# A change to a kernel

A Trainium2 kernel in raw Bass. Each change is traced through the code before it is run; then its result is given, and at the end why.

## The inputs

From the reference program:

~~~python
D_MODEL = 1024
BATCH = 1
SEQ = 256
DEPTH = 2
N_A = DEPTH // 2
N_B = DEPTH - N_A
Q_BLOCK = 128
RMS_EPS = 1e-6
FOX_HEADS = 16
FOX_HEAD_DIM = D_MODEL // FOX_HEADS
FOX_WIDTH = FOX_HEADS * FOX_HEAD_DIM
MLA_HEADS = 16
MLA_NOPE = 64
MLA_ROPE = 32
MLA_V = 64
KV_RANK = 4 * MLA_V
Q_RANK = 12 * MLA_V
ROPE_THETA = 10000.0
D_FF = ((8 * D_MODEL // 3 + 255) // 256) * 256
DEPTH_2 = 1
CHUNK = 64
N_MEM = 256
EPS = 1e-6
SB_HEADS = 8
SB_HEAD_DIM = 64
SB_WIDTH = SB_HEADS * SB_HEAD_DIM
SB_Q_BLOCK = 128
GDN_HEADS = 4
GDN_HEAD_DIM = 128
GDN_WIDTH = GDN_HEADS * GDN_HEAD_DIM
CONV_WIDTH = 4
X_HEADS = 4
X_HEAD_DIM = D_MODEL // X_HEADS
PEER_HEADS = 8
PEER_KEYS = 128
PEER_EXPERTS = PEER_KEYS * PEER_KEYS
PEER_TOPK = 16
PEER_QDIM = 256
PEER_TOKEN_BLOCK = 128
IN_SPLIT_SIZES = (SB_WIDTH, SB_WIDTH, SB_WIDTH, GDN_WIDTH, GDN_WIDTH, GDN_WIDTH, GDN_WIDTH,
                  GDN_HEADS, GDN_HEADS, D_MODEL, D_MODEL)
_drawn_inputs = setup_inputs
def setup_inputs(seed=0):
    out = dict(first_inputs(seed))
    for name, value in second_inputs(seed + 1).items():
        if name != "x":
            out[name + "_2"] = value
    return out
def setup_inputs(seed=0):
    import zlib
    import numpy as np
    out = dict(_drawn_inputs(seed))
    spreads = {}
    factors = {'kv_norm': 4.293,
     'ckv_norm': 3.917,
     'cq_norm': 5.163,
     'gdn_norm_g_2': 4.373,
     'g_cross_2': 6.994,
     'g_mem_2': 6.084,
     'g_final_2': 8.03,
     'g_peer_2': 8.0}
    for name, (base, spread) in spreads.items():
        noise = np.random.default_rng([zlib.crc32(name.encode()), seed]).standard_normal(out[name].shape)
        drawn = base * np.exp(spread * noise) if base else spread * noise
        out[name] = __import__('jax').numpy.asarray(drawn.astype(out[name].dtype))
    for name, factor in factors.items():
        out[name] = (out[name] * factor).astype(out[name].dtype)
    return out
~~~

## The kernel

This version passes the check below. Parts that the changes do not touch are left out, as marked.

~~~python
from contextlib import ExitStack, contextmanager
import numpy as np
import concourse.bass as bass
from concourse import mybir
F32, F32R, U32, I32 = mybir.dt.float32, mybir.dt.float32r, mybir.dt.uint32, mybir.dt.int32
ALU, ACT = mybir.AluOpType, mybir.ActivationFunctionType
AX = mybir.AxisListType.X
ds = bass.ds
P = 128
NT = 2
S = NT * P
D = 1024
KC = D // P
# ... lines 14 to 18 left out
PAIRS = 8
# ... lines 20 to 68 left out
class Tally:
# ... lines 70 to 72 left out
    def add(self, sem, n=1):
        if self.i is None:
            self.base[sem] = self.base.get(sem, 0) + n
        else:
            self.local[sem] = self.local.get(sem, 0) + n
# ... lines 78 to 81 left out
    def next(self, sem, n=1):
        self.add(sem, n)
        return self.due(sem)
    @contextmanager
    def loop(self, label, n):
        key = f"{self.name}:{label}"
        self.per = self.per_iter.get(key, {})
        with self.eng.Fori(0, n) as i:
            self.i = i
            yield i
        found = {s.name: k for s, k in self.local.items()}
        self.per_iter[key] = found
        for s, k in self.local.items():
            self.base[s] = self.base.get(s, 0) + n * k
        self.local, self.i, self.per = {}, None, {}
def program(nc, a, out, per_iter):
    with ExitStack() as ctx:
        def sb(name, shape, dt=F32):
            return ctx.enter_context(nc.sbuf_tensor(name, shape, dt))
        sems = {}
        def sem(name):
            if name not in sems:
                sems[name] = ctx.enter_context(nc.semaphore(name))
            return sems[name]
# ... lines 106 to 113 left out
        ps = ctx.enter_context(nc.psum_tensor("ps", [P, 8, 512], F32))
        CT = sb("CT", [P, NCONST])
        SLOT, SLOTR = zip(*(twin(f"SLOT{s}", [P, 4096]) for s in range(4)))
        H = sb("H", [P, NT, D])
        XS = sb("XS", [P, NT, D])
        XT, XTR = twin("XT", [P, KC, S])
        XT2, XT2R = twin("XT2", [P, KC, S])
        V = sb("V", [P, NT, D])
        OT, OTR = twin("OT", [P, KC, S])
        ROWG = sb("ROWG", [P, D])
        GCOL = sb("GCOL", [P, P])
        WF, WFR = twin("WF", [P, KC, 16])
        SS = sb("SS", [P, 16])
        RS = sb("RS", [P, 16])
        BF = sb("BF", [P, 16])
        SM = sb("SM", [P, 64])
        def const(name, rows=P):
            o, w = _COLS[name]
            return CT[0:rows, o:o + w]
        IDENT = const("ident")
        def arena(off, *shape, parts=P):
            n = int(np.prod(shape))
            v = AR[0:parts, off:off + n]
            assert off + n <= 18200, (off, n)
            if len(shape) == 1:
                return v
            names = "abcde"[:len(shape)]
            return v.rearrange(f"p ({' '.join(names)}) -> p {' '.join(names)}", **{m: k for m, k in zip(names, shape)})
        def halves(off, *shape):
            return view(ARH[:, off:off + int(np.prod(shape))], *shape)
        def view(x, *shape):
            names = "abcde"[:len(shape)]
            return x.rearrange(f"p ({' '.join(names)}) -> p {' '.join(names)}", **{m: k for m, k in zip(names, shape)})
        QT = arena(0, 2, S)
        KT = arena(512, 2, S)
        LG = arena(1024, 2, 512)
# ... lines 150 to 159 stand in the diff
        WPAD = arena(10592, KC, 96)
        KVA = arena(11360, NT, 768)
        CKT = arena(12896, 2, S)
# ... lines 163 to 166 left out
        WGU = halves(0, 2, 2, 2, KC, P)
# ... lines 168 to 218 left out
        POSI = sb("POSI", [P, S], I32)
        full = {r: [sem(f"full_{r}{b}") for b in range(8)] for r in "va"}
        free = {r: [sem(f"free_{r}{b}") for b in range(8)] for r in "va"}
# ... lines 222 to 227 stand in the diff
            shape = list(x.shape)
            names = "abc"[:len(shape) - 1]
            lhs = " ".join(names[:-1]) + f" ({names[-1]} o)"
            return x.rearrange(f"p {lhs} -> p {' '.join(names)} o", o=1).to_broadcast(shape + [n])
        def outer(x, n):
            return x.rearrange("p (o m) -> p o m", o=1).to_broadcast([x.shape[0], n, x.shape[1]])
        def hd(X, t, h):
            return X[:, t, h * P:(h + 1) * P]
# ... lines 236 to 243 left out
        def rows(w, c0, c1):
            return w[:, c0:c1].rearrange("(k p) n -> p k n", p=P)
        x_in, mem_in = a["x"][0].rearrange("(t p) d -> p t d", p=P), a["mem_2"][0].rearrange("(t p) d -> p t d", p=P)
        fw = a["fox_w_in"][0]
# ... lines 248 to 256 left out
        GAINS = [(n_, flat_rows(a[src])) for n_, src in (
# ... lines 258 to 261 left out
        def _(sp):
            T = Tally(sp, "sp", per_iter)
            def fill(s, *pairs, arrival=here):
                sp.wait_ge(used[s], T.due(used[s]))
                for dst, src in pairs:
                    sp.dma_start(dst, src).then_inc(arrival[s], 16)
                T.add(used[s])
            def slot(s, *shape):
                return view(SLOT[s][:, 0:int(np.prod(shape))], *shape)
            def row_gain(src):
                sp.wait_ge(sem("rowg_used"), T.due(sem("rowg_used")))
                sp.dma_start(ROWG[:], src.to_broadcast([P, D])).then_inc(sem("rowg_here"), 16)
                T.add(sem("rowg_used"))
            def qk(q_src, k_src):
                fill(0, (slot(0, q_src.shape[1], q_src.shape[2]), q_src))
                fill(1, (slot(1, k_src.shape[1], k_src.shape[2]), k_src))
            def dyn(w, off, n=P):
                return w[:, ds(off, n)].rearrange("(k p) n -> p k n", p=P)
# ... lines 280 to 290 left out
            sp.dma_start(IDENT, a["consts"][:, 0:P]).then_inc(sem("ident_here"), 16)
            sp.dma_start(H[:], x_in).then_inc(sem("x_here"), 16)
            for name, src in GAINS:
                r0 = g_at[name]
                sp.dma_start(SLOT[0][r0:r0 + src.shape[0], 0:P], src).then_inc(here[0], 16)
            T.add(used[0])
            sp.dma_start(WF[:], rows(fw, 3072, 3088)).then_inc(sem("wf_here"), 16)
            sp.dma_start(BF[:], a["fox_b_f"].to_broadcast([P, 16])).then_inc(sem("wf_here"), 16)
# ... lines 299 to 312 stand in the diff
            fill(1, (slot(1, 4, QR), w_dq[:, 0:4, :]))
            fill(2, (slot(2, 4, QR), w_dq[:, 4:8, :]))
            fill(3, (slot(3, 2, D), w_uv))
            qk(rows(w_uq, 0, 192), w_uk[:, :, 0:P])
            with T.loop("mla", PAIRS - 1) as i:
                qk(dyn(w_uq, i * 192 + 192, 192), w_uk[:, :, ds(i * P + P, P)])
# ... lines 319 to 328 left out
            sp.wait_ge(used[0], T.due(used[0]))
            fill(0, (slot(0, KC, 8), rows(w_in, 3584, 3592)))
            for k_, name in enumerate(("gdn_a_log_2", "gdn_dt_bias_2")):
                sp.dma_start(GSM[:, 4 * k_:4 * k_ + 4], a[name].to_broadcast([P, 4])).then_inc(sem("gsm_here"), 16)
            sp.dma_start(GDNG, a["gdn_norm_g_2"].rearrange("o d -> d o")).then_inc(sem("gsm_here"), 16)
# ... lines 334 to 339 left out
            sp.wait_ge(sem("merged_ready"), 1)
            sp.dma_start(MEM, mem_in).then_inc(sem("mem_here"), 16)
# ... lines 342 to 350 left out
            sp.wait_ge(used[1], T.due(used[1]))
# ... lines 352 to 356 left out
            for t in range(NT):
                sp.wait_ge(sem("result"), t + 1)
                sp.dma_start(y[:, t, :], H[:, t, :]).then_inc(sem("out_done"), 16)
            sp.wait_ge(sem("out_done"), 16 * NT)
        @block.tensor
        def _(pe):
            T = Tally(pe, "pe", per_iter)
            pending = []
            def first(ins):
                if pending:
                    ins.then_inc(pending.pop(0), 1)
            def take(*banks):
                for b in banks:
                    pe.wait_ge(free["v"][b], T.due(free["v"][b]))
                    pe.wait_ge(free["a"][b], T.due(free["a"][b]))
            evacuated = take
            def release(s):
                pending.append(used[s])
            def flush():
                for _ in range(len(pending)):
                    take(7)
                    first(pe.matmul(ps[:, 7, 0:1], const("zero"), CT[:, 0:1], start=True, stop=True))
            def group(outp, pairs):
                pairs = list(pairs)
                for n_, (l, r) in enumerate(pairs):
                    m = pe.matmul(outp, l, r, start=(n_ == 0), stop=(n_ == len(pairs) - 1))
                    if n_ < len(pairs) - 1:
                        first(m)
                return m
            def tr(outp, src):
                return pe.transpose(outp, src, IDENT)
            def slot(s, *shape):
                return view(SLOT[s][:, 0:int(np.prod(shape))], *shape)
# ... lines 390 to 411 left out
            def norm_t(reader="v"):
                turned(H, KC, reader=reader)
                evacuated(0, 1, 2, 3)
            def cols(X, t, k):
                return X[:, k, t * P:(t + 1) * P]
            def row_tile(s, banks, X, n=512, reader="v"):
                pe.wait_ge(here[s], T.next(here[s], 16))
                w = slot(s, KC, n)
                for t in range(NT):
                    take(banks[t])
# ... lines 422 to 427 stand in the diff
                    row_tile(2 + c, (2 * c, 2 * c + 1), X)
            def out_begin(ready):
                pe.wait_ge(here[2], T.next(here[2], 16))
                for t in range(NT):
                    take(6 + t)
                    for k in range(ready):
                        first(pe.matmul(ps[:, 6 + t, :], cols(OT, t, k), slot(2, KC, 512)[:, k, :], start=(k == 0), stop=False))
            def out_end(ready, bank):
                evacuated(bank)
                for t in range(NT):
                    for k in range(ready, KC):
                        m = pe.matmul(ps[:, 6 + t, :], cols(OT, t, k), slot(2, KC, 512)[:, k, :], start=False, stop=(k == KC - 1))
                    m.then_inc(full["v"][6 + t], 1)
                    T.add(free["v"][6 + t])
                release(2)
                row_tile(3, (2, 3), OT)
            def qk_part(s_):
                if s_ == 0:
                    take(0)
                pe.wait_ge(here[s_], T.next(here[s_], 16))
# ... lines 448 to 455 left out
            def flip(hh):
                pe.wait_ge(sem("probs_ready"), T.next(sem("probs_ready")))
                take(3 + hh)
                for n_ in range(3):
                    m = tr(ps[:, 3 + hh, n_ * P:(n_ + 1) * P], PR[:, hh, n_ * P:(n_ + 1) * P])
                    if n_ < 2:
                        first(m)
                m.then_inc(full["a"][3 + hh], 1)
                T.add(free["a"][3 + hh])
            def mix_values(i, hh):
                evacuated(3 + hh)
                if hh == 0:
                    take(5)
                v0, v1 = (V[:, kt, ds((i * 2 + hh) * 64, 64)] for kt in range(2))
                group(ps[:, 5, hh * 64:hh * 64 + 64], [(PT[:, hh, 0:P], v0)])
                m = group(ps[:, 5, P + hh * 64:P + hh * 64 + 64], [(PT[:, hh, P:2 * P], v0), (PT[:, hh, 2 * P:3 * P], v1)])
                if hh == 1:
                    m.then_inc(full["v"][5], 1)
                    T.add(free["v"][5])
            def turn():
                evacuated(5)
                take(2)
                for t in range(NT):
                    m = tr(ps[:, 2, t * P:(t + 1) * P], ON[:, t, :])
                m.then_inc(full["a"][2], 1)
                T.add(free["a"][2])
            def attend(i, turn_before=True):
                flip(0)
                flip(1)
                mix_values(i, 0)
                if turn_before:
                    turn()
                mix_values(i, 1)
            def thirds(l, r):
                return [(l(0), r(0)), (l(0), r(1)), (l(1), r(0))]
            def ffn(l):
# ... lines 492 to 494 left out
                pe.wait_ge(sem("xh_ready"), T.next(sem("xh_ready")))
# ... lines 496 to 523 left out
                pending.append(sem("dn_used1"))
# ... lines 525 to 527 left out
            T.add(free["a"][2])
            pe.wait_ge(here[0], T.next(here[0], 16 * len(GAINS)))
            take(0)
# ... lines 531 to 544 stand in the diff
            group(ps[:, 4, 0:16], [(const("upto"), LF[:, 0, :])])
            m = group(ps[:, 4, 16:32], [(const("upto"), LF[:, 1, :]), (const("ones"), LF[:, 0, :])])
            m.then_inc(full["v"][4], 1)
            T.add(free["v"][4])
            evacuated(4)
            take(5)
            for t in range(NT):
# ... lines 552 to 566 stand in the diff
                    take(1 + hh)
# ... lines 568 to 591 stand in the diff
            take(4)
            group(ps[0:96, 4, 0:S], ((WPAD[:, k, :], XT2[:, k, :]) for k in range(KC))).then_inc(full["a"][4], 1)
            T.add(free["a"][4])
            pe.wait_ge(here[0], T.next(here[0], 16))
            for t in range(NT):
                take(t)
                group(ps[:, t, 0:KVR], ((cols(XT2, t, k), slot(0, KC, 288)[:, k, 0:KVR]) for k in range(KC))).then_inc(full["a"][t], 1)
                T.add(free["a"][t])
            release(0)
            pe.wait_ge(here[1], T.next(here[1], 16))
            pe.wait_ge(here[2], T.next(here[2], 16))
# ... lines 603 to 617 left out
            pe.wait_ge(here[3], T.next(here[3], 16))
            for c in range(2):
                for t in range(NT):
                    b = (4, 5)[t]
                    take(b)
                    group(ps[:, b, :], ((cols(CKT, t, k), slot(3, 2, D)[:, k, 512 * c:512 * c + 512]) for k in range(2))).then_inc(full["v"][b], 1)
# ... lines 624 to 627 left out
            def mla_proj():
                pe.wait_ge(here[0], T.next(here[0], 16))
# ... lines 630 to 635 left out
                pe.wait_ge(here[1], T.next(here[1], 16))
# ... lines 637 to 682 left out
            def sb_sums():
                for hh in range(2):
# ... lines 685 to 690 left out
                    group(o_[:, S:3 * P], [(const("from_"), k_[:, S:3 * P])]).then_inc(full["v"][3 + hh], 1)
                    T.add(free["v"][3 + hh])
            def sb_mix(i):
                take(5)
                for hh in range(2):
                    pe.wait_ge(sem("probs_ready"), T.next(sem("probs_ready")))
# ... lines 697 to 904 left out
                pe.wait_ge(sem("probs_ready"), T.next(sem("probs_ready")))
# ... lines 906 to 999 left out
            pending.append(sem("co_used"))
            tile_turned(1, (1, 2))
            tile_query(1, (1, 2), 7)
            def query(q):
                if q == 0:
                    pe.wait_ge(here[0], T.next(here[0], 16))
                take(4 + q)
                group(ps[:, 4 + q, 0:S], ((PW[:, q, k, :], XT[:, k, :]) for k in range(KC))).then_inc(full["a"][4 + q], 1)
                T.add(free["a"][4 + q])
            def match():
                release(0)
                pe.wait_ge(here[1], T.next(here[1], 16))
# ... lines 1012 to 1044 left out
            for t in range(NT):
                for g in range(4):
                    mix_v(t, g)
                for b in (2 * t, 2 * t + 1):
                    pe.matmul(ps[:, b, 0:1], const("zero"), XT[:, 0, 0:1], start=False, stop=True).then_inc(full["v"][b], 1)
                    T.add(free["v"][b])
        @block.scalar
        def _(act):
# ... lines 1053 to 1055 left out
            def signal(name):
                spare.append(len(spare) % 64)
                act.copy(ASCR[:, spare[-1]:spare[-1] + 1], CT[:, 0:1]).then_inc(sem(name) if isinstance(name, str) else name, 1)
# ... lines 1059 to 1065 left out
            def probs(blocks):
                act.wait_ge(sem("max_ready"), T.next(sem("max_ready")))
                for n_, (dst, src) in blocks:
                    m = act.activation(dst, src, ACT.Exp, bias=SM[:, n_:n_ + 1], accum_out=SM[:, 8 + n_:9 + n_])
                m.then_inc(sem("probs_ready"), 1)
            def two_probs():
                for hh in range(2):
                    probs([(4 * hh + t, (PR[:, hh, c], LG[:, hh, c])) for t, c in enumerate((slice(0, P), slice(P, 3 * P)))])
            def turned_probs():
                for hh in range(2):
                    act.wait_ge(full["a"][3 + hh], T.next(full["a"][3 + hh]))
                    act.copy(PT[:, hh, 0:384], ps[:, 3 + hh, 0:384]).then_inc(free["a"][3 + hh], 1)
            def ot_copy(i, b=2):
                act.wait_ge(full["a"][b], T.next(full["a"][b]))
                act.copy(OT[:, ds(i, 1), :].rearrange("p o s -> p (o s)"), ps[:, b, 0:S]).then_inc(free["a"][b], 1)
            def qk_copy(scale):
                act.wait_ge(full["a"][0], T.next(full["a"][0]))
                act.mul(QT[:, 0, :], ps[:, 0, 0:S], scale)
                act.copy(KT[:, 0, :], ps[:, 0, S:2 * S]).then_inc(free["a"][0], 1)
            def high_gu(b):
                act.wait_ge(raw_here[b], T.next(raw_here[b], 32))
                act.copy(WGU[:, b, 0].rearrange("p g k n -> p (g k n)"), SLOT[b][:, 0:2 * KC * P]).then_inc(sem("high_ready"), 1)
            def high_dn(b):
                act.wait_ge(raw_here[2 + b], T.next(raw_here[2 + b], 16))
                act.wait_ge(sem(f"dn_used{b}"), T.due(sem(f"dn_used{b}")))
                act.copy(WDN[:, b, 0, :], SLOT[2 + b][:, 0:D]).then_inc(sem("high_ready"), 1)
# ... lines 1092 to 1095 left out
            def high_norm(dst, name):
                for g in range(4):
                    act.wait_ge(full["a"][g], T.next(full["a"][g]))
                    for k in (2 * g, 2 * g + 1):
                        m = act.activation(dst[:, k, :], ps[:, g, k % 2 * S:k % 2 * S + S], ACT.Copy, scale=gcol(name, k, 1))
                    m.then_inc(sem("norm_high"), 1)
# ... lines 1102 to 1114 left out
                for b in range(2):
                    gated(b)
            root()
# ... lines 1118 to 1123 stand in the diff
                act.wait_ge(full["a"][0], T.next(full["a"][0]))
                act.copy(QT[64:80, 0, :], IDENT[64:80, ds(h + 64, 1)].to_broadcast([16, S]))
                act.copy(QT[0:16, 1, :], IDENT[0:16, ds(h + 1, 1)].to_broadcast([16, S]))
                act.mul(QT[0:64, 0, :], ps[0:64, 0, 0:S], 0.125)
                act.mul(QT[64:P, 1, :], ps[64:P, 0, 0:S], 0.125).then_inc(free["a"][0], 1)
# ... lines 1129 to 1148 stand in the diff
            act.dma_start(WPAD[:, :, 64:96], rows(a["w_kv_a"], 256, 288)).then_inc(sem("wpad_here"), 16)
            act.wait_ge(sem("angle_ready"), T.next(sem("angle_ready")))
            act.activation(COS[0:96, 0, :], ANG[0:96, 0, :], ACT.Sin)
            act.activation(SIN[0:96, 0, :], ANG[0:96, 1, :], ACT.Sin).then_inc(sem("sin_ready"), 1)
            act.wait_ge(full["a"][4], T.next(full["a"][4]))
            act.copy(KRT[0:96, :], ps[0:96, 4, 0:S]).then_inc(free["a"][4], 1)
            for t in range(NT):
                act.wait_ge(full["a"][t], T.next(full["a"][t]))
                act.copy(KVA[:, t, 0:KVR], ps[:, t, 0:KVR]).then_inc(free["a"][t], 1)
# ... lines 1158 to 1160 left out
            for t in range(NT):
                for c in range(2):
                    b = (2, 3, 6, 7)[2 * t + c]
                    act.wait_ge(full["a"][b], T.next(full["a"][b]))
                    act.copy(KVA[:, t, 384 * c:384 * c + 384], ps[:, b, 0:384]).then_inc(free["a"][b], 1)
            signal("kva_ready")
            root()
            def mla_copy():
                act.wait_ge(full["a"][0], T.next(full["a"][0]))
                act.copy(QRAW[0:96, :, :], view(ps[0:96, 0, :], 2, S)).then_inc(free["a"][0], 1)
                act.wait_ge(full["a"][6], T.next(full["a"][6]))
                act.copy(KT[0:64, :, :], view(ps[0:64, 6, :], 2, S)).then_inc(free["a"][6], 1)
# ... lines 1173 to 1195 left out
            def sb_probs():
                for hh in range(2):
                    act.wait_ge(sem("expo_ready"), T.next(sem("expo_ready")))
                    act.activation(PR[:, hh, 0:384], LG[:, hh, 0:384], ACT.Exp).then_inc(sem("probs_ready"), 1)
# ... lines 1200 to 1217 left out
            for n_, b in enumerate((0, 7, 2, 3, 4, 5)):
                act.wait_ge(full["a"][b], T.next(full["a"][b]))
                act.copy(PRE[:, 2 * n_:2 * n_ + 2, CONV - 1:], view(ps[:, b, :], 2, S)).then_inc(free["a"][b], 1)
# ... lines 1221 to 1242 left out
            for t in range(NT):
                act.wait_ge(full["a"][4 + t], T.next(full["a"][4 + t]))
                act.copy(AT[:, t, :], ps[:, 4 + t, :]).then_inc(free["a"][4 + t], 1)
            signal("at_ready")
            gate_out(3, 1)
            for t in range(NT):
                act.wait_ge(full["a"][6 + t], T.next(full["a"][6 + t]))
                act.copy(QKT[:, t, :], ps[:, 6 + t, :]).then_inc(free["a"][6 + t], 1)
            for lev in range(1, 6):
                for t in range(NT):
                    act.wait_ge(full["a"][t], T.next(full["a"][t]))
                    act.copy(PP[:, t, :], ps[:, t, :]).then_inc(free["a"][t], 1)
# ... lines 1255 to 1257 left out
            for t in range(NT):
                act.wait_ge(full["a"][2 + t], T.next(full["a"][2 + t]))
                act.copy(WT[:, t, :], ps[:, 2 + t, :]).then_inc(free["a"][2 + t], 1)
# ... lines 1261 to 1265 left out
            def cross_copy():
# ... lines 1267 to 1269 left out
                act.copy(KT[:], view(ps[:, 6, :], 2, S)).then_inc(free["a"][6], 1)
            def cross_turned():
                act.wait_ge(full["a"][3], T.next(full["a"][3]))
                act.copy(PT[:, 0, :], ps[:, 3, :]).then_inc(free["a"][3], 1)
            def cross_out(i):
                act.wait_ge(full["a"][5], T.next(full["a"][5]))
                act.copy(OT[:, ds(i * 2, 2), :], view(ps[:, 5, :], 2, S)).then_inc(free["a"][5], 1)
# ... lines 1277 to 1294 left out
            def query_copy(q):
                act.wait_ge(full["a"][4 + q], T.next(full["a"][4 + q]))
                act.copy(QP[:, q, :], ps[:, 4 + q, 0:S]).then_inc(free["a"][4 + q], 1)
# ... lines 1298 to 1303 left out
            def diagonals(t, g):
                act.wait_ge(sem("av_ready"), T.next(sem("av_ready")))
                for j in range(4 * g, 4 * g + 4):
                    act.activation(DIAG[:, j, :], IDENT, ACT.Copy, scale=AV[:, t, j:j + 1]).then_inc(sem("diag_ready"), 1)
# ... lines 1308 to 1313 left out
            for t in range(NT):
                root_of(t)
                for q in range(2):
                    act.wait_ge(full["a"][4 + q], T.next(full["a"][4 + q]))
                    act.copy(QP[:, q, t * P:(t + 1) * P], ps[:, 4 + q, 0:P]).then_inc(free["a"][4 + q], 1)
# ... lines 1319 to 1326 left out
            weigh(1, between=lambda: root_of(0))
            root_of(1)
        @block.gpsimd
        def _(pool):
            T = Tally(pool, "pool", per_iter)
            pool.memset(QT[64:P, 0, :], 0.0)
# ... lines 1333 to 1338 stand in the diff
                for j in range(RING):
                    if j == LATE and first:
                        pool.wait_ge(sem("co_used"), 1)
                    pool.wait_ge(ring_used[j], T.next(ring_used[j]))
                    pool.indirect_dma_start(PAIR[j], None, pairs, bass.IndirectOffsetOnAxis(IX[:, t, j:j + 1], 0)).then_inc(gathered[j], 16)
# ... lines 1344 to 1347 left out
        def _(dve):
            T = Tally(dve, "dve", per_iter)
            chain = sem("dve_chain")
            TT, TS, STT = dve.tensor_tensor, dve.tensor_scalar, dve.scalar_tensor_tensor
            def settled(*banks):
                for b in banks:
                    dve.wait_ge(free["v"][b], T.due(free["v"][b]))
# ... lines 1355 to 1381 left out
            def gained(X, name, n_chunks, banks=(0, 1, 2, 3), X2=None, name2=None):
                for g in range(n_chunks // 2):
                    b = banks[g % len(banks)]
                    dve.wait_ge(full["v"][b], T.next(full["v"][b]))
                    src = view(ps[:, b, :], 2, S)
                    if X2 is not None:
                        TT(X2[:, 2 * g:2 * g + 2, :], src, inner(gcol(name2, 2 * g, 2), S), ALU.mult)
                    TT(X[:, 2 * g:2 * g + 2, :], src, inner(gcol(name, 2 * g, 2), S), ALU.mult).then_inc(free["v"][b], 1)
                    T.add(free["v"][b])
            def norm(name, X=None, X2=None, name2=None, src=None, squared=True):
                scaled(H if src is None else src, D, squared).then_inc(sem("xs_ready"), 1)
# ... lines 1393 to 1400 left out
            def residual(banks_of=lambda c, t: 2 * c + t, order=None):
                for c in range(2):
                    for t in range(NT):
# ... lines 1404 to 1408 left out
                        settled(b)
# ... lines 1410 to 1412 left out
            def neg_max(hh):
                link_before = [(0, slice(0, P)), (1, slice(P, 3 * P))]
                for t, c in link_before:
# ... lines 1416 to 1426 stand in the diff
                        m = TS(ON[:, t, hh * 64:hh * 64 + 64], ps[:, 5, t * P + hh * 64:t * P + hh * 64 + 64],
                               SM[:, 16 + 4 * hh + t:17 + 4 * hh + t], None, ALU.mult)
                m.then_inc(free["v"][5], 1)
                T.add(free["v"][5])
            def low(out_, x, high):
                return TT(out_, x, high.bitcast(F32), ALU.subtract)
# ... lines 1433 to 1436 left out
            def low_dn(b):
                dve.wait_ge(sem("high_ready"), T.next(sem("high_ready")))
                low(WDN[:, b, 1, :], SLOT[2 + b][:, 0:D], WDN[:, b, 0, :]).then_inc(used[2 + b], 1)
                signal(f"dn_split{b}")
            def gated(b):
# ... lines 1442 to 1446 left out
                low(HT[:, b, 1, :], SG[:, b, :], HT[:, b, 0, :]).then_inc(free["v"][4 + b], 1)
                T.add(free["v"][4 + b])
            def low_norm(dst, high, name):
                for g in range(4):
                    dve.wait_ge(sem("norm_high"), T.next(sem("norm_high")))
                    for k in (2 * g, 2 * g + 1):
                        m = STT(dst[:, k, :], ps[:, g, k % 2 * S:k % 2 * S + S], gcol(name, k, 1), high[:, k, :].bitcast(F32), ALU.mult, ALU.subtract)
                    m.then_inc(free["v"][g], 1)
                    T.add(free["v"][g])
                    settled(g)
                spare.append(34 + len(spare) % 24)
                return dve.tensor_copy(SM[:, spare[-1]:spare[-1] + 1], SM[:, 33:34])
# ... lines 1459 to 1462 left out
            def ffn(l):
                scaled(H, D, squared=True).then_inc(sem("xs_ready"), 1)
                low_norm(XH[:, 1], XH[:, 0], f"ffn{l}").then_inc(sem("xh_ready"), 1)
# ... lines 1466 to 1483 left out
            dve.wait_ge(sem("ident_here"), T.next(sem("ident_here"), 16))
            scaled(H, D).then_inc(sem("xs_ready"), 1)
            dve.wait_ge(full["v"][0], T.next(full["v"][0]))
# ... lines 1487 to 1498 stand in the diff
            dve.wait_ge(chain, T.next(chain))
            signal("logf_ready")
            dve.wait_ge(full["v"][4], T.next(full["v"][4]))
            dve.tensor_copy(CQ[:], view(ps[:, 4, 0:32], NT, 16)).then_inc(free["v"][4], 1)
            T.add(free["v"][4])
            dve.wait_ge(full["v"][5], T.next(full["v"][5]))
            TS(CUMT[:], ps[0:16, 5, 0:S], -1.0, None, ALU.mult).then_inc(free["v"][5], 1)
# ... lines 1506 to 1511 stand in the diff
                    dve.wait_ge(full["v"][1 + hh], T.next(full["v"][1 + hh]))
                    STT(LG[:, hh, 0:P], ps[:, 1 + hh, 0:P], CQ[:, 0, ds(i * 2 + hh, 1)], CAUSAL[:, P:2 * P], ALU.add, ALU.add)
                    STT(LG[:, hh, P:3 * P], ps[:, 1 + hh, P:3 * P], CQ[:, 1, ds(i * 2 + hh, 1)], CAUSAL, ALU.add, ALU.add).then_inc(free["v"][1 + hh], 1)
# ... lines 1515 to 1527 stand in the diff
            signal("wpad_here")
            norm("attn1", X2=XT2, name2="kv")
            dve.wait_ge(sem("pos_here"), T.next(sem("pos_here"), 16))
            R96 = slice(0, 96)
# ... lines 1532 to 1537 left out
            for n_, quarter in ((0, 0.25), (1, 0.0)):
                x, k = ANG[R96, n_, :], posf
                TS(k, ang, 1.0 / TWO_PI, quarter, ALU.mult, ALU.add).then_inc(chain, 1)
# ... lines 1541 to 1543 left out
                TS(k, k, MAGIC, None, ALU.subtract).then_inc(chain, 1)
# ... lines 1545 to 1551 left out
                TS(x, x, quarter * TWO_PI, 3.1415925, ALU.add, ALU.min).then_inc(chain, 1)
# ... lines 1553 to 1629 left out
            def sb_tail():
# ... lines 1631 to 1637 left out
                dve.tensor_copy(ON[:], view(ps[:, 5, 0:S], 2, P)).then_inc(free["v"][5], 1)
# ... lines 1639 to 1646 left out
            T.add(sem("probs_ready"), 8)
# ... lines 1648 to 1823 left out
                dve.tensor_reduce(SM[:, 0:2], view(LG[:, 0, :], 2, S), AX, ALU.max, negate=True).then_inc(sem("max_ready"), 1)
            def cross_tail():
                dve.wait_ge(sem("probs_ready"), T.next(sem("probs_ready")))
# ... lines 1827 to 1879 left out
            def route(t, ready=False):
# ... lines 1881 to 1909 left out
                TT(view(CAND[:, t, :], 16, 16), inner(TV[:, t, 0, :], 16), outer(TV[:, t, 1, :], 16), ALU.add).then_inc(chain, 1)
# ... lines 1911 to 1958 left out
            def finish(t):
# ... lines 1960 to 1972 left out
                TS(RS[:, t:t + 1], SS[:, 2:3], 1.0 / D, EPS, ALU.mult, ALU.add).then_inc(chain, 1)
# ... lines 1974 to 1987 left out
            with T.loop("peer", PH - 1) as i:
                for t in range(NT):
                    unit(t)
                    route(t)
            unit(0)
# ... lines 1993 to 2007 stand in the diff
    "pe:ffn1": dict(gu_split0=1, free_v4=1, gu_split1=1, free_v5=1, dn_split0=1, dn_split1=1),
    "pe:sb": dict(free_v1=1, free_v2=1, slot_here0=16, slot_here1=16, free_a0=1, keep_ready=2, free_v3=1, free_v4=1, free_a6=1,
        probs_ready=2, free_v5=1),
# ... lines 2011 to 2024 stand in the diff
    "dve:ffn1": dict(silu_ready=2, dve_chain=4, free_v4=1, high_ready=4, free_v5=1),
    "dve:sb": dict(full_v1=1, free_v1=1, full_v2=1, free_v2=1, ln_ready=2, dve_chain=2, full_v3=1, free_v3=1, full_v4=1,
        free_v4=1, full_v5=1, free_v5=1),
    "dve:cross": dict(full_v1=1, free_v1=1, probs_ready=1, dve_chain=1, full_v4=1, free_v4=1),
    "dve:peer": dict(gathered0=32, gathered1=32, gathered2=32, gathered3=32, gate_exp=2, dve_chain=32, gathered4=32, gathered5=32,
# ... lines 2030 to 2055 left out
~~~

## The check

Each version is built for the chip and then run in the instruction-level simulator with its race detector on. The run must end, and the outputs must be finite and agree with the reference within bounds. A version can fail by a data race, a semaphore race, a deadlock, NaN or inf, wrong values, a read of memory that it has not written, or a refusal by the build. The simulator fills memory that was never written with NaN and refuses most reads of bytes that still belong to an earlier tile.

## Change 1, to the kernel above

~~~diff
--- before.py
+++ after.py
@@ -150,10 +150,14 @@
         PR = arena(2048, 2, 512)
         PT = arena(3072, 2, 512)
         ON = arena(4096, 2, 128)
-        LF = arena(8704, NT, 16)
-        LF2 = arena(8736, NT, 16)
-        CQ = arena(8768, NT, 16)
-        CUMT = arena(8800, S, parts=16)
+        XHL = (XTR, XT2R)
+        WFH, WFL = halves(8704, KC, 16), WFR[:]
+        HIGH = [halves(4608, 2, KC, P), halves(6656, 2, KC, P), halves(9216, KC, 512), halves(13312, KC, 512)]
+        OTHL = (OTR, view(SLOTR[0][:, 2048:4096], KC, S))
+        LF = arena(8832, NT, 16)
+        LF2 = arena(8864, NT, 16)
+        CQ = arena(8896, NT, 16)
+        CUMT = arena(8928, S, parts=16)
         QRAW = arena(9056, 2, S)
         COS = arena(9568, 2, S)
         SIN = arena(10080, 2, S)
@@ -222,6 +226,8 @@
         here = [sem(f"slot_here{s}") for s in range(4)]
         used = [sem(f"slot_used{s}") for s in range(4)]
         raw_here = [sem(f"raw_here{s}") for s in range(4)]
+        split = [sem("pair_split"), sem("pair_split"), sem("split2"), sem("split3")]
+        weight_high = sem("weight_high")
         ring_used = [sem(f"ring_used{j}") for j in range(RING)]
         gathered = [sem(f"gathered{j}") for j in range(RING)]
         def inner(x, n):
@@ -299,14 +305,18 @@
             fill(2, (slot(2, KC, 512), rows(fw, 2048, 2560)))
             sp.dma_start(CT[:, P:], a["consts"][:, P:]).then_inc(sem("const_here"), 16)
             fill(3, (slot(3, KC, 512), rows(fw, 2560, 3072)))
+            def pair(i):
+                w = slot(i % 2, 2, KC, P)
+                fill(i % 2, (w[:, 0], rows(fw, i * P, i * P + P)), (w[:, 1], rows(fw, D + i * P, D + i * P + P)))
+            pair(0)
+            pair(1)
             sp.wait_ge(sem("cumt_ready"), 1)
             sp.wait_ge(sem("pads_ready"), 1)
             sp.dma_start(KT[64:80, 0, :], CUMT).then_inc(sem("negcum_here"), 16)
             sp.dma_start(KT[0:16, 1, :], CUMT).then_inc(sem("negcum_here"), 16)
-            qk(rows(fw, 0, P), rows(fw, D, D + P))
-            with T.loop("fox", PAIRS - 1) as i:
-                qk(dyn(fw, i * P + P), dyn(fw, i * P + (D + P)))
             two_tiles(a["fox_w_o"][0])
+            for i in range(2, PAIRS):
+                pair(i)
             ffn(0)
             fill(0, (slot(0, KC, 288), rows(a["w_kv_a"], 0, 288)))
             sp.dma_start(POSI[0:96, :], a["positions"].to_broadcast([96, S])).then_inc(sem("pos_here"), 16)
@@ -422,6 +432,23 @@
                     group(ps[:, banks[t], 0:n], ((cols(X, t, k), w[:, k, :]) for k in range(KC))).then_inc(full[reader][banks[t]], 1)
                     T.add(free[reader][banks[t]])
                 release(s)
+            def parted(s, n=1, loads=1):
+                T.add(here[s], 16 * loads)
+                pe.wait_ge(split[s], T.next(split[s], n))
+            def low_of(s, *shape):
+                return view(SLOTR[s][:, 0:int(np.prod(shape))], *shape)
+            def tile_thirds(X, t, s, ks):
+                w = (HIGH[s], low_of(s, KC, 512))
+                return sum((thirds(lambda h: cols(X[h], t, k), lambda h: w[h][:, k, :]) for k in ks), [])
+            def row_thirds(s, banks, X, n, between=None):
+                parted(s, n)
+                for t in range(NT):
+                    take(banks[t])
+                    group(ps[:, banks[t], :], tile_thirds(X, t, s, range(KC))).then_inc(full["v"][banks[t]], 1)
+                    T.add(free["v"][banks[t]])
+                    if t == 0 and between:
+                        between()
+                release(s)
             def out_proj(X, bank):
                 evacuated(bank)
                 for c in range(2):
@@ -531,14 +558,20 @@
             tr(ps[:, 0, 0:P], SLOT[0][:, 0:P]).then_inc(full["v"][0], 1)
             T.add(free["v"][0])
             release(0)
-            norm_t()
+            norm_t("a")
             pe.wait_ge(sem("wf_here"), T.next(sem("wf_here"), 32))
             take(4)
-            for t in range(NT):
-                m = group(ps[:, 4, 16 * t:16 * t + 16], ((cols(XT, t, k), WF[:, k, :]) for k in range(KC)))
-            m.then_inc(full["v"][4], 1)
+            pe.wait_ge(sem("xh_ready"), T.next(sem("xh_ready")))
+            group(ps[0:16, 4, 0:S], sum((thirds(lambda h: (WFH, WFL)[h][:, k, :], lambda h: XHL[h][:, k, :]) for k in range(KC)), [])).then_inc(full["v"][4], 1)
             T.add(free["v"][4])
-            row_tile(2, (0, 1), XT)
+            def logits_back():
+                evacuated(4)
+                take(5)
+                for t in range(NT):
+                    m = pe.transpose(ps[:, 5, 16 * t:16 * t + 16], CUMT[:, t * P:(t + 1) * P], IDENT[0:16, 0:16])
+                m.then_inc(full["v"][5], 1)
+                T.add(free["v"][5])
+            row_thirds(2, (0, 1), XHL, 4, between=logits_back)
             pe.wait_ge(sem("logf_ready"), T.next(sem("logf_ready")))
             pe.wait_ge(sem("const_here"), T.next(sem("const_here"), 16))
             take(4)
@@ -552,15 +585,31 @@
                 m = tr(ps[0:16, 5, t * P:(t + 1) * P], CQ[:, t, :])
             m.then_inc(full["v"][5], 1)
             T.add(free["v"][5])
-            row_tile(3, (2, 3), XT)
+            row_thirds(3, (2, 3), XHL, 4)
             evacuated(2, 3)
-            def fox_proj():
+            def fox_proj(i):
+                p = i % 2
+                parted(p, loads=2)
+                w = (HIGH[p], low_of(p, 2, KC, P))
                 for s_, b in ((0, 0), (1, 6)):
                     take(b)
-                    pe.wait_ge(here[s_], T.next(here[s_], 16))
-                    group(ps[:, b, 0:S], ((slot(s_, KC, P)[:, k, :], XT[:, k, :]) for k in range(KC))).then_inc(full["a"][b], 1)
+                    group(ps[:, b, 0:S], sum((thirds(lambda h: w[h][:, s_, k, :], lambda h: XHL[h][:, k, :]) for k in range(KC)), [])).then_inc(full["a"][b], 1)
                     T.add(free["a"][b])
-                    release(s_)
+                release(p)
+            def fox_turn():
+                evacuated(5)
+                take(7)
+                for t in range(NT):
+                    m = tr(ps[:, 7, t * P:(t + 1) * P], ON[:, t, :])
+                m.then_inc(full["a"][7], 1)
+                T.add(free["v"][7])
+            def fox_attend(i):
+                flip(0)
+                flip(1)
+                mix_values(i, 0)
+                if i:
+                    fox_turn()
+                mix_values(i, 1)
             def fox_scores():
                 evacuated(0, 6)
                 for hh in range(2):
@@ -568,24 +617,30 @@
                     first(pe.matmul(ps[:, 1 + hh, 0:P], QT[:, hh, 0:P], KT[:, hh, 0:P], start=True, stop=True))
                     pe.matmul(ps[:, 1 + hh, P:3 * P], QT[:, hh, P:S], KT[:, hh, :], start=True, stop=True).then_inc(full["v"][1 + hh], 1)
                     T.add(free["v"][1 + hh])
-            fox_proj()
+            fox_proj(0)
             pe.wait_ge(sem("negcum_here"), T.next(sem("negcum_here"), 32))
-            flush()
-            assert not pending
+            for i in range(PAIRS - 1):
+                fox_scores()
+                fox_proj(i + 1)
+                fox_attend(i)
             fox_scores()
-            fox_proj()
-            attend(0, turn_before=False)
-            assert not pending
-            with T.loop("fox", PAIRS - 2) as i:
-                fox_scores()
-                fox_proj()
-                attend(i + 1)
-                assert not pending
-            fox_scores()
-            out_begin(PAIRS - 2)
-            attend(PAIRS - 1)
-            turn()
-            out_end(PAIRS - 2, 2)
+            parted(2, 4)
+            evacuated(7)
+            for t, b in ((0, 6), (1, 0)):
+                take(b)
+                for n_, (l_, r_) in enumerate(tile_thirds(OTHL, t, 2, range(PAIRS - 2))):
+                    first(pe.matmul(ps[:, b, :], l_, r_, start=(n_ == 0), stop=False))
+            fox_attend(PAIRS - 1)
+            fox_turn()
+            evacuated(7)
+            for t, b in ((0, 6), (1, 0)):
+                pairs = tile_thirds(OTHL, t, 2, range(PAIRS - 2, KC))
+                for n_, (l_, r_) in enumerate(pairs):
+                    m = pe.matmul(ps[:, b, :], l_, r_, start=False, stop=(n_ == len(pairs) - 1))
+                m.then_inc(full["v"][b], 1)
+                T.add(free["v"][b])
+            release(2)
+            row_thirds(3, (2, 3), OTHL, 4)
             ffn(0)
             norm_t()
             pe.wait_ge(sem("wpad_here"), T.next(sem("wpad_here"), 17))
@@ -1118,6 +1173,9 @@
             act.wait_ge(sem("ident_here"), T.next(sem("ident_here"), 16))
             for credit in (free["a"][3], free["a"][5], free["a"][2], *ring_used):
                 signal(credit)
+            act.wait_ge(sem("wf_here"), 32)
+            act.copy(WFH, WF[:]).then_inc(sem("norm_high"), 1)
+            high_norm(XHL[0], "attn0")
             act.wait_ge(sem("absz_ready"), T.next(sem("absz_ready")))
             softplus_part(LF2[:]).then_inc(sem("ln_ready"), 1)
             def fox_copy(h):
@@ -1129,20 +1187,19 @@
                 act.wait_ge(full["a"][6], T.next(full["a"][6]))
                 act.copy(KT[0:64, 0, :], ps[0:64, 6, 0:S])
                 act.copy(KT[64:P, 1, :], ps[64:P, 6, 0:S]).then_inc(free["a"][6], 1)
+            def fox_turned(i):
+                act.wait_ge(full["a"][7], T.next(full["a"][7]))
+                act.copy(OTHL[0][:, i, :], ps[:, 7, 0:S]).then_inc(sem("ot_high"), 1)
             act.wait_ge(sem("pads_ready"), 1)
             fox_copy(0)
-            two_probs()
-            fox_copy(2)
-            turned_probs()
-            with T.loop("fox", PAIRS - 2) as i:
+            for i in range(PAIRS):
                 two_probs()
-                fox_copy(i * 2 + 4)
+                if i < PAIRS - 1:
+                    fox_copy(2 * i + 2)
                 turned_probs()
-                ot_copy(i)
-            two_probs()
-            turned_probs()
-            ot_copy(PAIRS - 2)
-            ot_copy(PAIRS - 1)
+                if i:
+                    fox_turned(i - 1)
+            fox_turned(PAIRS - 1)
             ffn(0)
             root()
             act.wait_ge(sem("wpad_here"), 1)
@@ -1333,6 +1390,27 @@
             pool.memset(QT[0:64, 1, :], 0.0)
             pool.memset(KT[64:P, 0, :], 0.0)
             pool.memset(KT[0:64, 1, :], 0.0).then_inc(sem("pads_ready"), 1)
+            def quarter(s, g, low=False):
+                if g == 0:
+                    pool.wait_ge(here[s], T.next(here[s], 16))
+                ks = slice(2 * g, 2 * g + 2)
+                raw = view(SLOT[s][:], KC, 512)[:, ks, :]
+                if not low:
+                    pool.tensor_copy(HIGH[s][:, ks, :], raw).then_inc(weight_high, 1)
+                    return
+                pool.tensor_copy(HIGH[s][:, ks, :], raw).then_inc(sem("pool_high"), 1)
+                pool.wait_ge(sem("pool_high"), T.next(sem("pool_high")))
+                pool.tensor_tensor(view(SLOTR[s][:], KC, 512)[:, ks, :], raw, HIGH[s][:, ks, :].bitcast(F32), ALU.subtract).then_inc(split[s], 1)
+            T.add(here[0], 16 * len(GAINS))
+            pool.wait_ge(sem("pads_ready"), 1)
+            for s in (2, 3):
+                for g in range(4):
+                    quarter(s, g)
+            for n_ in range(PAIRS):
+                p = n_ % 2
+                pool.wait_ge(here[p], T.next(here[p], 32))
+                pool.tensor_copy(HIGH[p], view(SLOT[p][:, 0:2 * KC * P], 2, KC, P)).then_inc(weight_high, 1)
+                quarter(2 + n_ // 4, n_ % 4, low=True)
             pairs = a["peer_uv"]
             def gather(t, first=False):
                 pool.wait_ge(sem("expert_ready"), T.next(sem("expert_ready")))
@@ -1416,11 +1494,13 @@
                     m = dve.tensor_reduce(SM[:, 4 * hh + t:4 * hh + t + 1], LG[:, hh, c], AX, ALU.max, negate=True)
                 m.then_inc(sem("max_ready"), 1)
             CAUSAL = const("causal")
-            def attend_tail(i):
+            def attend_tail(i, between=None):
                 for hh in range(2):
                     dve.wait_ge(sem("probs_ready"), T.next(sem("probs_ready")))
                 dve.reciprocal(SM[:, 16:24], SM[:, 8:16]).then_inc(chain, 1)
                 dve.wait_ge(chain, T.next(chain))
+                if between:
+                    between()
                 dve.wait_ge(full["v"][5], T.next(full["v"][5]))
                 for hh in range(2):
                     for t in range(NT):
@@ -1487,12 +1567,29 @@
             dve.tensor_copy(GCOL[:], ps[:, 0, 0:P]).then_inc(free["v"][0], 1)
             T.add(free["v"][0])
             settled(0)
-            gained(XT, "attn0", KC)
+            def low_quarters(s):
+                for g in range(4):
+                    ks = slice(2 * g, 2 * g + 2)
+                    dve.wait_ge(weight_high, T.next(weight_high))
+                    low(view(SLOTR[s][:], KC, 512)[:, ks, :], view(SLOT[s][:], KC, 512)[:, ks, :], HIGH[s][:, ks, :]).then_inc(split[s], 1)
+            def low_pair(i):
+                p = i % 2
+                dve.wait_ge(weight_high, T.next(weight_high))
+                low(view(SLOTR[p][:, 0:2 * KC * P], 2, KC, P), view(SLOT[p][:, 0:2 * KC * P], 2, KC, P), HIGH[p]).then_inc(split[p], 1)
             dve.wait_ge(sem("wf_here"), T.next(sem("wf_here"), 32))
+            dve.wait_ge(sem("norm_high"), T.next(sem("norm_high")))
+            low(WFL, WF[:], WFH).then_inc(chain, 1)
+            dve.wait_ge(chain, T.next(chain))
+            low_norm(XHL[1], XHL[0], "attn0").then_inc(sem("xh_ready"), 1)
+            low_quarters(2)
             dve.wait_ge(full["v"][4], T.next(full["v"][4]))
-            TT(LF[:], view(ps[:, 4, 0:32], NT, 16), outer(BF[:], NT), ALU.add).then_inc(free["v"][4], 1)
+            dve.tensor_copy(CUMT[:], ps[0:16, 4, 0:S]).then_inc(free["v"][4], 1)
             T.add(free["v"][4])
-            settled(4)
+            low_quarters(3)
+            dve.wait_ge(full["v"][5], T.next(full["v"][5]))
+            TT(LF[:], view(ps[:, 5, 0:32], NT, 16), outer(BF[:], NT), ALU.add).then_inc(free["v"][5], 1)
+            T.add(free["v"][5])
+            settled(5)
             absolute(LF2[:], LF[:]).then_inc(sem("absz_ready"), 1)
             dve.wait_ge(sem("ln_ready"), T.next(sem("ln_ready")))
             STT(LF[:], LF[:], 0.0, LF2[:], ALU.min, ALU.subtract).then_inc(chain, 1)
@@ -1506,6 +1603,8 @@
             T.add(free["v"][5])
             settled(5)
             signal("cumt_ready")
+            low_pair(0)
+            low_pair(1)
             values(lambda c, t: 2 * c + t)
             def fox_scores(i):
                 for hh in range(2):
@@ -1515,13 +1614,18 @@
                     T.add(free["v"][1 + hh])
                     settled(1 + hh)
                     neg_max(hh)
-            with T.loop("fox", PAIRS - 1) as i:
+            def turned_low(i):
+                dve.wait_ge(sem("ot_high"), T.next(sem("ot_high")))
+                TT(OTHL[1][:, i, :], ps[:, 7, 0:S], OTHL[0][:, i, :].bitcast(F32), ALU.subtract).then_inc(free["v"][7], 1)
+                T.add(free["v"][7])
+            for i in range(PAIRS):
                 fox_scores(i)
-                attend_tail(i)
-            fox_scores(PAIRS - 1)
-            attend_tail(PAIRS - 1)
+                attend_tail(i, between=(lambda: low_pair(i + 2)) if i + 2 < PAIRS else None)
+                if i:
+                    turned_low(i - 1)
+            turned_low(PAIRS - 1)
             first_gu()
-            residual(lambda c, t: (6, 2)[c] + t)
+            residual(lambda c, t: ((6, 0), (2, 3))[c][t])
             ffn(0)
             dve.memset(WPAD[:], 0.0).then_inc(chain, 1)
             dve.wait_ge(chain, T.next(chain))
@@ -1993,15 +2097,12 @@
             unit(1, between=lambda: finish(0))
             finish(1)
 PER_ITER = {
-    "sp:fox": dict(slot_used0=1, slot_used1=1),
     "sp:ffn0": dict(slot_used0=1, slot_used1=1, slot_used2=1, slot_used3=1),
     "sp:mla": dict(slot_used0=1, slot_used1=1),
     "sp:ffn1": dict(slot_used0=1, slot_used1=1, slot_used2=1, slot_used3=1),
     "sp:sb": dict(slot_used0=1, slot_used1=1),
     "sp:cross": dict(slot_used0=1, slot_used1=1),
     "sp:route": dict(slot_used0=1, slot_used1=1),
-    "pe:fox": dict(free_v1=1, free_v2=1, slot_here0=16, free_a0=1, slot_here1=16, free_a6=1, probs_ready=2, free_a3=1, free_a4=1,
-        free_a2=1, free_v5=1),
     "pe:ffn0": dict(gu_split0=1, free_v4=1, gu_split1=1, free_v5=1, dn_split0=1, dn_split1=1),
     "pe:mla": dict(free_v1=1, free_v2=1, slot_here0=16, free_a0=1, slot_here1=16, free_a6=1, free_v7=1, probs_ready=2, free_a3=1,
         free_a4=1, free_a2=1, free_v5=1),
@@ -2011,14 +2112,12 @@
     "pe:cross": dict(free_v1=1, slot_here0=16, free_a0=1, slot_here1=16, free_a6=1, probs_ready=1, free_a3=1, free_a5=1,
         free_v4=1),
     "pe:peer": dict(slot_here0=16, free_a4=1, diag_ready=32, free_a5=1, slot_here1=16, free_v7=1),
-    "act:fox": dict(max_ready=2, full_a0=1, full_a6=1, full_a3=1, full_a4=1, full_a2=1),
     "act:ffn0": dict(full_a4=1, raw_here0=32, full_a5=1, raw_here1=32, raw_here2=16, dn_used0=1, raw_here3=16, dn_used1=1),
     "act:mla": dict(max_ready=2, full_a0=1, full_a6=1, full_a3=1, full_a4=1, full_a2=1),
     "act:ffn1": dict(full_a4=1, raw_here0=32, full_a5=1, raw_here1=32, raw_here2=16, dn_used0=1, raw_here3=16, dn_used1=1),
     "act:sb": dict(absz_ready=2, act_chain=2, full_a0=1, expo_ready=2, full_a6=1),
     "act:cross": dict(max_ready=1, full_a0=1, full_a6=1, full_a3=1, full_a5=1),
     "act:peer": dict(full_a4=1, dots_ready=8, av_ready=8, full_a5=1, best_ready=2),
-    "dve:fox": dict(full_v1=1, free_v1=1, full_v2=1, free_v2=1, probs_ready=2, dve_chain=1, full_v5=1, free_v5=1),
     "dve:ffn0": dict(silu_ready=2, dve_chain=4, free_v4=1, high_ready=4, free_v5=1),
     "dve:mla": dict(full_v1=1, free_v1=1, full_v2=1, free_v2=1, full_v7=1, dve_chain=2, free_v7=1, probs_ready=2, full_v5=1,
         free_v5=1),
~~~

### Trace

**Step 1. The hunks in order.**
- Arena: `HIGH[0..3]`, `WFH` at 8704 and `OTHL` are added; LF, LF2, CQ and CUMT move up by 128.
- Semaphores: `split` (pair_split twice, split2, split3) and `weight_high`.
- sp: `pair(0..7)` replaces the loop; pairs 2 to 7 come after `two_tiles`.
- pe: `parted`, `row_thirds`, `fox_proj(i)`, `fox_turn` on bank 7, output projection on banks 6, 0, 2, 3.
- act: WFH copy, `high_norm(XHL[0])`, `fox_turned`.
- pool: `quarter` and pair copies.
- dve: low parts, logits through CUMT and bank 5, `turned_low`, residual banks.
- PER_ITER: the fox keys go.

**Step 2. Do the arena ranges overlap?** ON ends at 4352. HIGH[0] is 4608 to 6656, HIGH[1] 6656 to 8704, WFH 8704 to 8832, LF to 8864, LF2 to 8896, CQ to 8928, CUMT to 9184. HIGH[2] is 9216 to 13312, HIGH[3] 13312 to 17408, below 18200. OTHL's low half is columns 2048 to 4096 of slot 0; the gains use 0:128 and each pair 0:2048. All are disjoint.

**Step 3. First norm and WF.** ACT waits wf_here 32 (WF 16 plus BF 16), copies WF into WFH and raises norm_high to 1. DVE waits 1, writes WFL over WF and waits its chain. `high_norm` adds four; `low_norm` takes 2 to 5. Can ACT read GCOL too early? The GCOL copy increments free v0, and the turned tile in bank 0 must take that bank, if the left-out `turned` does so as its other callers need. `low_norm` releases free v, which `evacuated(0, 1, 2, 3)` covers. The body of `turned` with reader "a" and the writer of SM[:, 33:34] stand in left-out lines.

**Step 4. Logits.** Bank 4 gets [16, 256] from 24 products; DVE copies it to CUMT and frees v4. `logits_back` waits for that, takes 5 and transposes [16,128] to [128,16] with a 16x16 identity. DVE adds BF from bank 5. The later `TS(CUMT, ...)` follows full v5 of a later PE group, so PE's reads of CUMT have completed: the Trainium skill's TensorE page says matmuls complete in program order.

**Step 5. Value tiles.** Pool makes four high quarters of slot 2, then of slot 3; DVE takes weight_high 1 to 4 and 5 to 8 and raises split2 and split3 to 4. Each in-place low write follows pool's read of that quarter. PE's release of slot 2 is popped by the two-pair logf group, the release of slot 3 inside `fox_proj(0)`.

**Step 6. Can the start deadlock?** Pool at n_=0 raises weight_high to 9, then needs here[2] at 32. That load needs cumt_ready and used[2]. DVE signals cumt_ready before `low_pair(0)`, and PE pops used[2] before CUMT is made. Slot 2 arrives, pool makes the low quarter and does n_=1, weight_high 10. `low_pair(1)` and then `values` proceed. The slot 3 load waits on used[3], which needs `fox_proj(0)`, which needs only pair_split 1. Pair 2 follows. No cycle.

**Step 7. Semaphore counts.** used[0]: one for the gains and four for pairs 0, 2, 4, 6, against PE's five releases. used[1]: four against four. here[0] on pool starts at 16*len(GAINS) and advances 32 per pair; PE's `parted(loads=2)` adds the same. split2 goes to 4 from DVE, then to 8 from pool. Could pool's increments meet the first wait? Pool's low quarters need here[2]=32, after used[2], after PE passed 4. They cannot. The same chain holds for split3.

**Step 8. Reuse of HIGH and the slots.** Pool at n_=2 overwrites HIGH[0] only after pair 2 has landed, which needs used[0] from the first matmul of `fox_scores(0)`, behind `fox_proj(0)`. In `quarter(low=True)` the pool_high wait sits between the copy and the subtraction, which the GPSIMD page asks of dependent Pool instructions where cores differ. Both are SBUF operands, legal for Pool.

**Step 9. Fox loop, trips 0, 3, 7.**
- Trip 0: scores banks 1 and 2; proj(1) into 0 and 6 after `fox_copy(0)` freed them; flips, mix, no turn. DVE runs `low_pair(2)` in attend_tail; its pair load needs used[0], already popped by scores(0).
- Trip 3: PE turns ON of 2 into bank 7 between the two mixes. DVE writes ON of 3 only after full v5, behind the transposes. ACT copies bank 7 to OTR[2] and raises ot_high; DVE reads bank 7 after that and frees v7. So ACT and DVE never read the bank together.
- Trip 7: no proj. `parted(2, 4)` waits split2=8, reached at n_=3. `evacuated(7)` waits six frees, turned_low(0) to (5), matching range(6).

**Step 10. Output projection.** Banks 6 and 0 open with one start each, take their free a credits from `fox_copy(7)`, and stay open while attention uses 3, 4, 5, 7. No start touches 6 or 0 meanwhile, so has_written stays. The final `fox_turn` waits attend_tail(7) and turned_low(6); ACT does fox_turned(6) then (7). Chunks 6 and 7 are added, then slot 3 goes into banks 2 and 3. Residual maps c=0 to (6, 0), c=1 to (2, 3): a match.

**Step 11. Handover to the ffn.** WGU covers 0 to 8192, over HIGH[0] and most of HIGH[1]. ACT's `high_gu` follows `fox_turned(7)`, thus PE's last transpose and every projection and mix. DVE's low part follows high_ready. SP's slot 0 load touches 0:2048, not OTHL. The later 2304-column load comes after all the ffn's slot 0 loads and their releases. Does WDN lie over HIGH[3] while PE still reads it? Its address and ACT's order of `high_dn` are left out; HIGH[2] is protected by used[2].

**Step 12. Operands and leftovers.** Every matmul operand of a thirds group is an f32r view written through that view (XTR, XT2R, WFR, SLOTR, OTR, halves). Lambdas over k, s_ and i are called at once. With the fox loops go their four PER_ITER keys; the `flush()` goes too, and `fox_scores(0)` pops the pending release. The initial free a2 credit stays matched by `T.add(free["a"][2])`.

**Step 13. Weighing.** No printed line shows a fault. The riskiest new access is DVE's low half of OT in slot 0's upper columns, closed by pairs and gate loads staying in 0:2048 and by `evacuated(7)` before PE reads. The residual risk is the unseen placement of WDN and XH against HIGH[3], a possible race. The forecast is a pass.

Verdict before the run: it passes the check (chance of passing: 77 in 100).

### Result

The version passed the check. It also gave the right result on a Trainium2 chip.

## Why change 1 passed

A near version failed with a data race:

~~~text
RaceCondition: Single-core race (core 0)
READ(OT_R_56) without proper synchronization with prior op WRITE(OT_R_56) which is Activation instruction #127, but this READ is only synchronized with Activation instructions through #126.
Prior Instruction I-5034 : ACT TensorCopy wait:S[full_a7]>=6 out=[dt.float32r@OT_R_56_set+1280:[[2048, 128], [1, 256]]] in=[dt.float32@ps_set+3584:[[4096, 128], [1, 256]]]  update:S[ot_high]++1
[cut]
~~~

From that version to this one:

~~~diff
--- before.py
+++ after.py
@@ -626,4 +626,5 @@
             fox_scores()
             parted(2, 4)
+            evacuated(7)
             for t, b in ((0, 6), (1, 0)):
                 take(b)
~~~

The easiest break was the early half of the output projection. PE reads `tile_thirds(OTHL, t, 2, range(PAIRS - 2))`, chunks 0 to 5 of both OT halves, while ACT and DVE may still be writing chunk 5.

Six turns precede it, in `fox_attend(1)` to `fox_attend(6)`. `fox_turn` does `T.add(free["v"][7])`, so `evacuated(7)` waits for the sixth release. That release comes from `turned_low(5)`, which first waits `ot_high` and so follows ACT's copy; one wait covers both halves.

Nothing else there does. The sixth turn's `take(7)` covers only five releases. `parted(2, 4)` waits on split2, whose last increments come from Pool. `take(6)` and `take(0)` are met by `fox_copy(14)`, which ACT issues before `fox_turned(5)`.

The near version drops only this `evacuated(7)`. Its message names I-5034: `full_a7`>=6, output at +1280 = 5 × 256, update `ot_high`. That is `fox_turned(5)` writing chunk 5. The READ is ordered only through ACT #126. The reader is not named, but is likely the first PE matmul using chunk 5. DVE's low half of that chunk would be equally unordered; the message does not show it.

The deciding rule, that a reader must wait for the writer's completion, comes from the message and agrees with the Trainium skill's overview: engines synchronize only through semaphores.

The trace in hindsight. Step 9 decided it: `evacuated(7)` waits six frees, from turned_low(0) to (5), matching range(6); step 13 names the same line as what guards the OT halves. The near run confirms that this wait is needed. Recounted: six turns, 24 products, split2 at 8, weight_high 9 and 10, five releases of slot 0, WGU at 8192. Two details of the trace are false, though neither changes the forecast. Step 10 takes the credits of banks 6 and 0 from `fox_copy(7)`, a call that does not exist: pair 7 is copied by `fox_copy(14)`. Step 6 says that `fox_proj(0)` needs only pair_split 1, but it stands behind `evacuated(2, 3)`, thus behind DVE's `values` and `low_pair(1)`; of the loads behind `cumt_ready` these need only the slot 2 load, so there is still no cycle.

Step 3 rested on left-out `turned` and the writer of SM[:, 33:34], and step 11 on the unseen place of WDN and the order of `high_dn`. The pass, in the simulator and on the chip, shows no fault from them, though the lines stay unseen. Step 10 did not say that the credits from `fox_copy(14)`, pair 7, come too early to order chunk 5.

To carry over. When a projection starts accumulating before its last inputs are made, count for the highest chunk it reads which release proves that chunk written, and check that bank credits or a later turn's wait do not stop one release short.
